# A change to a kernel

A Trainium2 kernel in raw Bass. Each change is traced through the code before it is run; then its result is given, and at the end why.

## The inputs

From the reference program:

~~~python
D_MODEL = 1024
BATCH = 1
SEQ = 1024
DEPTH = 2
N_MIXERS = 2
N_A_LAYERS = (DEPTH + 1) // 2
N_B_LAYERS = DEPTH // 2
A_HEADS = 16
A_HEAD_DIM = 64
A_WIDTH = A_HEADS * A_HEAD_DIM
DILATION_PAIRS = ((128, 1), (512, 4), (2048, 16))
N_DIL = len(DILATION_PAIRS)
A_QBLOCK = 128
A_IN_COLS = N_DIL * 3 * A_WIDTH + A_WIDTH
SSM_INNER = 2 * D_MODEL
SSM_HEAD_DIM = 64
SSM_HEADS = SSM_INNER // SSM_HEAD_DIM
SSM_STATE = 128
SSM_GROUPS = 4
SSM_CONV = 5
SSM_CHUNK = 128
SSM_CONV_DIM = SSM_INNER + 2 * SSM_GROUPS * SSM_STATE
SSM_IN_COLS = SSM_INNER + SSM_CONV_DIM + 2 * SSM_HEADS
DEEPNORM_ALPHA = (2 * DEPTH) ** 0.25
DEEPNORM_BETA = (8 * DEPTH) ** -0.25
LN_EPS = 1e-5
RMS_EPS = 1e-5
kernel_name = "hybrid_dilated_attn_ssd_encoder"
_drawn_inputs = setup_inputs
def setup_inputs(seed: int = 0) -> dict:
    key = jax.random.key(seed)
    ks = jax.random.split(key, 20)
    f32 = jnp.float32
    nrm = lambda k, shape, scale: jax.random.normal(k, shape, f32) * scale
    x = jax.random.normal(ks[0], (BATCH, SEQ, D_MODEL), f32)
    c = jax.random.normal(ks[1], (BATCH, D_MODEL), f32)
    ada_w = nrm(ks[2], (DEPTH, D_MODEL, 3 * D_MODEL), D_MODEL ** -0.5)
    ada_b = nrm(ks[3], (DEPTH, 3 * D_MODEL), 0.02)
    ln_g = 1.0 + nrm(ks[4], (DEPTH, D_MODEL), 0.02)
    ln_b = nrm(ks[5], (DEPTH, D_MODEL), 0.02)
    a_w_in = nrm(ks[6], (N_A_LAYERS, D_MODEL, A_IN_COLS), D_MODEL ** -0.5)
    a_w_out = nrm(ks[7], (N_A_LAYERS, A_WIDTH, D_MODEL), DEEPNORM_BETA * A_WIDTH ** -0.5)
    b_w_in = nrm(ks[8], (N_B_LAYERS, D_MODEL, SSM_IN_COLS), D_MODEL ** -0.5)
    b_conv_w = nrm(ks[9], (N_B_LAYERS, SSM_CONV, SSM_CONV_DIM), SSM_CONV ** -0.5)
    b_conv_b = nrm(ks[10], (N_B_LAYERS, SSM_CONV_DIM), 0.02)
    dt0 = jnp.exp(jax.random.uniform(ks[11], (N_B_LAYERS, 2, SSM_HEADS), f32,
                                     math.log(1e-3), math.log(1e-1)))
    b_dt_bias = dt0 + jnp.log(-jnp.expm1(-dt0))
    b_a_log = jnp.log(jax.random.uniform(ks[12], (N_B_LAYERS, 2, SSM_HEADS), f32, 1.0, 16.0))
    b_d = 1.0 + nrm(ks[13], (N_B_LAYERS, SSM_HEADS), 0.02)
    b_norm_w = 1.0 + nrm(ks[14], (N_B_LAYERS, SSM_INNER), 0.02)
    b_w_out = nrm(ks[15], (N_B_LAYERS, SSM_INNER, D_MODEL), DEEPNORM_BETA * SSM_INNER ** -0.5)
    return {"x": x, "c": c, "ada_w": ada_w, "ada_b": ada_b, "ln_g": ln_g, "ln_b": ln_b,
            "a_w_in": a_w_in, "a_w_out": a_w_out,
            "b_w_in": b_w_in, "b_conv_w": b_conv_w, "b_conv_b": b_conv_b,
            "b_dt_bias": b_dt_bias, "b_a_log": b_a_log, "b_d": b_d,
            "b_norm_w": b_norm_w, "b_w_out": b_w_out}
def setup_inputs(seed=0):
    import zlib
    import numpy as np
    out = dict(_drawn_inputs(seed))
    spreads = {}
    factors = {'ada_b': 4.64, 'b_conv_b': 8.0, 'b_d': 8.0, 'b_norm_w': 8.0}
    for name, (base, spread) in spreads.items():
        noise = np.random.default_rng([zlib.crc32(name.encode()), seed]).standard_normal(out[name].shape)
        drawn = base * np.exp(spread * noise) if base else spread * noise
        out[name] = __import__('jax').numpy.asarray(drawn.astype(out[name].dtype))
    for name, factor in factors.items():
        out[name] = (out[name] * factor).astype(out[name].dtype)
    return out
~~~

## The kernel

This version passes the check below. Parts that the changes do not touch are left out, as marked.

~~~python
from contextlib import ExitStack
import concourse.bass as bass
from concourse import mybir
F32 = mybir.dt.float32
F32R = mybir.dt.float32r
ALU = mybir.AluOpType
ACT = mybir.ActivationFunctionType
P = 128
SEQ = 1024
D = 1024
KT = D // P
HALF = 512
DEPTH = 2
# ... lines 14 to 17 left out
PAIRS = HEADS // 2
DILS = (1, 4, 16)
RADIUS = 64
MASKED = -2.0 ** 100
KC0 = SEQ + 2 * RADIUS
VT2, Q2, K2, VT0, Q0, K0, GATE, VT1, Q1, K1 = range(10)
FIRST_TILES = (VT0, Q0, K0, VT1, Q1, K1)
# ... lines 25 to 32 left out
        g, which = TILE_GROUP[kind]
# ... lines 34 to 72 left out
class Chain:
    def __init__(self, eng, sem, base):
        self.eng, self.sem, self.base, self.n = eng, sem, base, 0
    def link(self, ins):
        self.n += 1
        ins.then_inc(self.sem, 1)
        self.eng.wait_ge(self.sem, self.base + self.n)
def bcast(ap, n):
    return ap.unsqueeze(len(ap.shape)).broadcast_to(list(ap.shape) + [n])
def attention_phase(nc, io, keep):
    with ExitStack() as ctx:
        def sb(name, shape, dt=F32):
            return ctx.enter_context(nc.sbuf_tensor(name, shape, dt))
        def ps(name, shape):
            return ctx.enter_context(nc.psum_tensor(name, shape, F32))
        def sem(name):
            return nc.alloc_semaphore(name)
        ident = keep["ident"]
        nw = sb("num_wide", [P, 6, SEQ])
        num, wide = nw[:, 0:3], nw[:, 3:6]
        w_raw = sb("w_raw", [P, 2, KT, P])
        w_hi, w_lo = sb("w_hi", [P, 2, KT, P], F32R), sb("w_lo", [P, 2, KT, P], F32R)
        with nc.sbuf_tensor("y_last", [P, 2, SEQ], F32R) as y_last:
            pass
        qk2 = sb("qk2", [P, 2, SEQ])
        with nc.sbuf_tensor("a_slot", [P, 2 * SEQ], F32) as a_slot:
            pass
# ... lines 100 to 107 stand in the diff
        slope = sb("slope", [P, 2])
        qscale = sb("qscale", [P, 2])
        prob = sb("prob", [P, 2, HALF])
# ... lines 111 to 116 left out
        bcol = sb("ada_b_cols", [P, 2, 3 * KT])
        ones = sb("ones", [P, 1])
        trunk = keep["trunk"]
# ... lines 120 to 125 stand in the diff
        EIGHTH = 3 * D // 8
        n_rows = nw[:, 3:6].rearrange("p a c -> p (a c)").rearrange("p (k c) -> p k c", k=KT)
        n_acc = n_rows[:, 0, :]
        NE = EIGHTH // P
        pp = ps("pp", [P, 2, HALF])
# ... lines 131 to 141 stand in the diff
        acc = [pp, sp_, tp, op]
        MT = SEQ // P
        W_OUT0 = 10 * PAIRS
# ... lines 145 to 154 left out
        c_in, c_exp, b_in, ones_set = sem("c_in"), sem("c_exp"), sem("b_in"), sem("ones_set")
        a_in, a_used = [sem(f"a_in{i}") for i in range(AR)], sem("a_used")
        g_in, g_used = [sem("g_in0"), sem("g_in1")], sem("g_used")
        n_in, n_used = [sem("n_in0"), sem("n_in1")], sem("n_used")
        x_in = [sem(f"xT_in{i}") for i in range(KT // 2)]
        brow_in = sem("brow_in")
        col_full, mods_ready = sem("col_full"), sem("mods_ready")
        h_made, h_hi, h_lo = [sem("h_made0"), sem("h_made1")], sem("h_hi"), sem("h_lo")
        gate_full, gate_copied, gate_out = sem("gate_full"), sem("gate_copied"), sem("gate_out")
        ncol_full, n_set = sem("ncol_full"), sem("n_set")
        m_step = sem("m_step")
        const_in = sem("const_in")
        w_in = [sem("w_in0"), sem("w_in1")]
        hi_done, lo_done = sem("hi_done"), sem("lo_done")
        pp_full, pp_free = sem("pp_full"), sem("pp_free")
        s_full, s_free = sem("s_full"), sem("s_free")
        tops_begun, p_ready = sem("tops_begun"), sem("p_ready")
        t_full, t_free = sem("t_full"), sem("t_free")
# ... lines 173 to 202 left out
        def programs(block, after):
            @block.sync
            def _(sp):
                def load(n, slot):
                    sp.dma_start(w_raw[:, slot], io["a_w"][n]).then_inc(w_in[slot], 16)
                def stats_out(g):
                    for s in range(2):
                        for h in range(2):
                            r0, p0 = 32 * s + 8 * h + 16 * g, slice(16 * h, 16 * h + 16)
# ... lines 212 to 231 left out
                def weights_out(j):
# ... lines 233 to 237 left out
                    rows = io["merge_rows"].rearrange("g (h t) -> h g t", h=2)
                    for h in range(2):
                        sp.dma_start(wide[HD * h:HD * h + HD], rows[h].partition_broadcast(HD)
# ... lines 241 to 247 stand in the diff
                                 ).then_inc(g_in[k % 2], 16)
                def load_next(e):
                    for half in range(2):
                        src = io["ada_w"][1, HALF * half:HALF * half + HALF, bass.ds(EIGHTH * e, EIGHTH)]
                        sp.dma_start(n_rows[:, 4 * half:4 * half + 4, :],
                                     src.rearrange("(k p) c -> p k c", p=P)).then_inc(n_in[half], 16)
                def load_first(n):
# ... lines 255 to 288 stand in the diff
                sp.wait_ge(gate_copied, 1)
                sp.dma_start(io["gate_row"][0:1, :], g_row).then_inc(gate_out, 16)
                with sp.Fori(0, PAIRS - 1) as j:
                    for f in range(4, 14):
# ... lines 293 to 297 left out
                        sp.wait_ge(lo_done, 10 * j + (6 + f - 1))
                        load(10 * j + (6 + f), f % 2)
                    weights_out(j)
                def load_w_out(k):
                    n = W_OUT0 + k
                    sp.wait_ge(lo_done, n - 1)
# ... lines 304 to 328 left out
                after["load"](sp, 0)
                after["load_constants"](sp)
                for m in range(MT):
# ... lines 332 to 334 left out
                    sp.dma_start(io["x1"][m], x1[:, m]).then_inc(out_sent, 16)
                    if m == 1:
                        after["load"](sp, 1)
# ... lines 338 to 347 stand in the diff
                        pool.wait_ge(wide_in, 32 * j + 32)
                    pool.wait_ge(o_free, 10 * j + 2 + (4, 8, 10)[g])
                    nc.gpsimd.tensor_tensor(wide[:, g, :], wide[:, g, :], num[:, g, :],
                                            ALU.mult).then_inc(num_used, 1)
                def merge(j):
# ... lines 353 to 360 left out
                    y = keep["trunk"][:].rearrange("p (m k i r) -> p k r m i", k=PAIRS, m=SEQ // P, r=16)
                    y = y[:, j] if isinstance(j, int) else y[:, bass.ds(j, 1)].rearrange(
                        "p a r m i -> p (a r) m i")
                    a, b = (t.rearrange("p (r m i) -> p r m i", r=16, m=SEQ // P)
# ... lines 365 to 380 left out
                for k in range(KT):
                    n = W_OUT0 + k
                    pool.wait_ge(hi_done, n + 1)
                    nc.gpsimd.tensor_tensor(wo_lo[:, k, :], w_raw[:, n % 2].rearrange("p k c -> p (k c)"),
                                            wo_hi[:, k, :].bitcast(F32), ALU.subtract).then_inc(lo_done, 1)
# ... lines 386 to 393 left out
            @block.tensor
            def _(pe):
# ... lines 396 to 402 stand in the diff
                                pp[:, par, :], w[:, slot, k, :],
                                keep[h][:, k, half * HALF:(half + 1) * HALF],
                                start=(k == 0 and n == 0), stop=(k == KT - 1 and n == 2))
                    if part == 3:
                        last.then_inc(pp_full, 1)
                def scores(j, d):
                    g, n0, nt = duo_of(d)
                    if d == 0:
                        pe.wait_ge(pp_free, 20 * j + 8)
                    if d == 4:
                        pe.wait_ge(pp_free, 20 * j + 14)
                    if d == 8:
                        pe.wait_ge(pp_free, 20 * j + 20)
                    pe.wait_ge(s_free, UNITS * j + (2 * d + 2))
                    for t in range(nt):
                        n = n0 + t
                        k0, (c, w) = first_key(g, n), score_columns(g, t)
                        for h in range(2):
                            rows = slice(HD * h, HD * h + HD)
                            last = nc.tensor.matmul(sp_[:, h, c:c + w],
                                                    qT[g][rows, P * n:P * n + P],
                                                    kT[g][rows, k0:k0 + w], start=True, stop=True)
                            if t == nt - 1:
                                last.then_inc(s_full, 1)
                def transpose_probs(j, u, at, par):
                    pe.wait_ge(p_ready, UNITS * j + (u + 1))
                    pe.wait_ge(t_free, T0 + at + 1)
# ... lines 430 to 432 left out
                    last.then_inc(t_full, 1)
                def transpose_v(at, par, half, units_done):
                    pe.wait_ge(pp_free, units_done)
                    pe.wait_ge(t_free, at + 1)
                    for c in range(4):
                        c0 = half * HALF + c * P
                        last = nc.tensor.transpose(tp[:, par, c * P:(c + 1) * P],
                                                   vT[:, c0:c0 + P], ident[:])
                    last.then_inc(t_full, 1)
# ... lines 442 to 446 left out
                def transpose_stats(at, par):
                    pe.wait_ge(t_free, at + 1)
                    nc.tensor.transpose(tp[:, par, 0:P], mz[:], ident[:]).then_inc(t_full, 2)
                def transpose_stats_and_sum(j, at, par):
                    pe.wait_ge(t_free, at + 1)
                    nc.tensor.transpose(tp[:, par, 0:P], mz[:], ident[:])
                    pe.wait_ge(n_used, KT * j + 2 * KT)
                    next_sums(par).then_inc(t_full, 2)
                def transpose_early_stats(at, par):
                    pe.wait_ge(t_free, at + 1)
                    nc.tensor.transpose(tp[0:64, par, 0:P], mz[:, 0:64], ident[:]).then_inc(t_full, 2)
                def out_products(m, ks):
                    last = None
                    for k in ks:
                        if m == 0:
                            pe.wait_ge(lo_done, W_OUT0 + k + 1)
                        if k < PAIRS - 1:
                            hi, lo = y_hi[:, m % 2, k, :], y_lo[:, m % 2, k, :]
                        else:
                            hi, lo = (y_last[:, i, m * P:(m + 1) * P] for i in range(2))
# ... lines 467 to 473 left out
                def values(j, d, at):
                    g, n0, nt = duo_of(d)
                    pe.wait_ge(t_free, T0 + at + 3)
# ... lines 477 to 486 left out
                    for t in range(nt):
                        n = n0 + t
                        keys = (n, (n + 1) % 8) if g == 0 else (n,)
                        for i, kt in enumerate(keys):
# ... lines 491 to 498 left out
                def gate_products():
                    for half in range(2):
                        last = nc.tensor.matmul(op[0:1, half, :], ones[:], g_acc[:, half * HALF:(half + 1) * HALF],
# ... lines 502 to 525 stand in the diff
                        next_sums(0).then_inc(ncol_full, 1)
                        scores(0, 0)
                    for part in range(4):
                        project(un, un % 2, un // 2, un // 2 % 2, un % 2, part)
# ... lines 530 to 539 stand in the diff
                        for part in parts:
                            project(20 * j + 12 + u, u % 2, 10 * j + (6 + u // 2), u // 2 % 2, u % 2, part)
                def new_v(j, d, table):
# ... lines 543 to 571 left out
                def last_pair(j):
                    for d in range(DUOS):
# ... lines 574 to 583 left out
                        if d in FIRST_TILE_AT:
                            if d == 5:
                                pe.wait_ge(pp_free, 20 * PAIRS + 2)
# ... lines 587 to 597 left out
                for m in range(1, 4):
                    if m == 1:
                        pe.wait_ge(s_free, UNITS * PAIRS + 2)
                    elif m == 2:
# ... lines 602 to 618 left out
                    after["transpose_x"](pe, k, 0)
                    out_products(MT - 1, (k,)).then_inc(part_done if k < PAIRS - 1 else chunk_done, 1)
            @block.scalar
# ... lines 622 to 637 stand in the diff
                            act.wait_ge(y_done, j + 1)
                        else:
                            act.wait_ge(gate_done, 2 * j + 1)
                        by_r = src.rearrange("p (i r) -> p r i", r=16)
                        nc.scalar.activation(th[:].rearrange("p (r i) -> p r i", r=16), by_r, ACT.Tanh,
                                             scale=0.5)
                        dst = gate[:].rearrange("p (r i) -> p r i", r=16)[:, :, 32 * half:32 * half + 32]
                        put(dst, by_r, scale=0.5).then_inc(pp_free, 1)
                        return
                    g, which = TILE_GROUP[kind]
                    buf = (qT[g], kT[g], vT)[which]
                    kw = {"scale": qscale[:, scale_col:scale_col + 1]} if which == 0 else {}
                    if g == 0 and which > 0:
                        if half == 0:
                            if which == 1:
                                put(buf[:, SEQ + RADIUS:KC0], src[:, 0:RADIUS])
                            ins = put(buf[:, RADIUS:RADIUS + HALF], src)
                        elif which == 1:
                            put(buf[:, 0:RADIUS], src[:, HALF - RADIUS:HALF])
                            ins = put(buf[:, RADIUS + HALF:RADIUS + SEQ], src)
                        else:
                            put(buf[:, 0:RADIUS], src[:, HALF - RADIUS:HALF])
                            ins = put(buf[:, RADIUS + HALF:SEQ], src[:, 0:HALF - RADIUS])
                    elif g == 0:
                        dst = buf[:].rearrange("p (n r i) -> p n i r", n=8, r=16)
                        ins = put(dst[:, 4 * half:4 * half + 4],
                                  src.rearrange("p (n i r) -> p n i r", n=4, r=16), **kw)
                    elif g == 1 and which == 0:
                        dst = buf[:].rearrange("p (r b a i) -> p b i a r", r=4, b=2, a=4)
                        ins = put(dst[:, half], src.rearrange("p (i a r) -> p i a r", a=4, r=4), **kw)
                    else:
                        d = DILS[g]
                        dst = buf[:, 0:SEQ].rearrange("p (r i) -> p i r", r=d)
                        ins = put(dst[:, t0 // d:(t0 + HALF) // d, :],
                                  src.rearrange("p (i r) -> p i r", r=d), **kw)
                    ins.then_inc(pp_free, 1)
# ... lines 674 to 683 left out
                def numerators(j, d):
# ... lines 685 to 691 left out
                    elif g == 1:
# ... lines 693 to 702 left out
                act.sem_inc(pp_free, 2)
# ... lines 704 to 706 left out
                split_hi(0, 0, 1)
                def modulated(dst, k):
                    return nc.scalar.activation(dst, trunk[:, k * D:(k + 1) * D], ACT.Identity,
                                                bias=mods[:, 0, k:k + 1], scale=mods[:, 0, KT + k:KT + k + 1])
                for k in range(KT):
                    if k % 2 == 0:
# ... lines 713 to 732 stand in the diff
                evacuate(0, 11, 1, K1, 1, 0)
                def weights_at(j, f):
                    split_hi(10 * j + (6 + f), f % 2, 5 * j + (3 + f // 2 + 1))
                def unit(j, n, kinds, table):
                    k = kinds[n // 2]
                    if k in (VT2, VT0, VT1) and n % 2 == 0:
                        before = {VT2: None, VT0: ("v", 2, 1), VT1: ("v", 0, 1)}[k]
                        act.wait_ge(t_full, T0 + NT * j + (table[before] + 1 if before else 0))
                    evacuate(j, 20 * j + 12 + n, n % 2, k, n % 2, 0 if k == Q2 else 1)
                def first_duo(j, before):
# ... lines 743 to 749 left out
                    unit(j, 0, STEP_TILES, T_AT)
                STEP_TILES = tuple(range(10))
                first_duo(0, False)
                with act.Fori(0, PAIRS - 1) as j:
                    for d in range(1, DUOS):
                        unit(j, 2 * d - 1, STEP_TILES, T_AT)
# ... lines 756 to 769 left out
                def split_w_out(k):
                    n = W_OUT0 + k
                    act.wait_ge(w_in[n % 2], 16 * (n // 2 + 1))
                    if k == 0:
                        act.wait_ge(pp_full, 20 * PAIRS)
                    put(wo_hi[:, k, :], w_raw[:, n % 2].rearrange("p k c -> p (k c)")).then_inc(hi_done, 1)
                def split_y(m):
                    if m < 2:
                        act.wait_ge(y_done, PAIRS)
                        act.wait_ge(pp_full, 20 * PAIRS - 2 + 2 * m)
# ... lines 780 to 836 left out
            def _(dve):
# ... lines 838 to 852 left out
                def copy_t(ev, at, par, last_pair=False):
                    dve.wait_ge(t_full, at + 1)
# ... lines 855 to 870 left out
                def silu(j, unit, half):
                    dve.wait_ge(pp_free, 20 * j + 12 + unit + 3)
# ... lines 873 to 887 left out
                cm_ = Chain(dve, m_step, 0)
# ... lines 889 to 893 left out
                def weigh_rows(k, acc, src, used):
                    if k == 0:
                        ins = nc.vector.tensor_scalar(acc, src, cond[:, k:k + 1], None, ALU.mult)
                    else:
                        dve.wait_ge(used, k)
                        ins = nc.vector.scalar_tensor_tensor(acc, src, cond[:, k:k + 1], acc, ALU.mult, ALU.add)
                    ins.then_inc(used, 1)
                def weigh_next(e, ks):
                    for k in ks:
                        if k % 4 == 0:
                            dve.wait_ge(n_in[k // 4], 16 * e + 16)
                        if k == 0:
                            ins = nc.vector.tensor_scalar(n_acc, n_acc, cond[:, 0:1], None, ALU.mult)
                        else:
                            dve.wait_ge(n_used, KT * e + k)
                            ins = nc.vector.scalar_tensor_tensor(n_acc, n_rows[:, k, :], cond[:, k:k + 1], n_acc,
                                                                 ALU.mult, ALU.add)
                        ins.then_inc(n_used, 1)
                def columns_next(e, par):
                    return nc.vector.tensor_copy(mods[:, 1, bass.ds(NE * e, NE)], tp[:, par, P:P + NE])
                def gate_row():
                    dve.wait_ge(gate_full, 1)
# ... lines 916 to 950 stand in the diff
                    dve.wait_ge(g_in[k % 2], 16 * (k // 2 + 1))
                    weigh_rows(k, g_acc, g_ring[k % 2], g_used)
                for at in range(2):
                    copy_t(("v", at // 2, at % 2), at, at % 2)
                weigh_next(0, range(KT))
                gate_row()
                for at in range(2, T0):
                    copy_t(("v", at // 2, at % 2), at, at % 2)
# ... lines 959 to 961 left out
                ch0.link(nc.vector.tensor_scalar(slope[:], slope[:], -1.0, None, ALU.mult))
# ... lines 963 to 1005 left out
                dve.wait_ge(b_in, 48)
# ... lines 1007 to 1046 left out
                def normalise(m):
# ... lines 1048 to 1050 left out
                    for n in range(2):
                        ins = nc.vector.tensor_tensor(t[:, n * HALF:(n + 1) * HALF], acc[m % 4][:, n, :],
                                                      gate_r[:, n * HALF:(n + 1) * HALF], ALU.mult)
                    ins.then_inc(acc_free, 1)
# ... lines 1055 to 1091 left out
                lc.link(nc.vector.tensor_tensor(t, t, lng_r, ALU.mult))
                dve.wait_ge(out_ready, MT - 1)
                nc.vector.tensor_tensor(t, t, lnb_r, ALU.add).then_inc(out_ready, 1)
        return programs, {"last_lo": last_lo, "chunk_done": chunk_done, "acc_free": acc_free,
                          "out_ready": out_ready, "out_sent": out_sent, "gate_out": gate_out, "n_set": n_set,
                          "spent": ((hi_done, W_OUT0 + KT), (lo_done, W_OUT0 + KT), (pp_full, 20 * PAIRS),
                                    (pp_free, 20 * PAIRS + 2), (s_full, UNITS * PAIRS),
                                    (s_free, UNITS * PAIRS + 2), (p_ready, UNITS * PAIRS), (tops_begun, UNITS * PAIRS),
                                    (o_full, DUOS * PAIRS), (o_free, DUOS * PAIRS + 2), (y_done, PAIRS),
# ... lines 1101 to 1108 stand in the diff
SH = SSM_INNER // HD
NS = 128
GROUPS = 4
GH = SH // GROUPS
TAPS = 5
CH = SEQ // P
XB = 6
# ... lines 1116 to 1130 left out
def state_space_phase(nc, io, keep, first):
    with ExitStack() as ctx:
        def sb(name, shape, dt=F32):
            return ctx.enter_context(nc.sbuf_tensor(name, shape, dt))
        def ps(name, shape):
            return ctx.enter_context(nc.psum_tensor(name, shape, F32))
        def sem(name):
            return nc.alloc_semaphore(f"{name}_s")
        GW = GH * HD
        W2 = 2 * SH
        w_raw = sb("w_raw_s", [P, KT, P])
        w_hi = sb("w_hi_s", [P, 2, KT, P], F32R)
        w_lo = sb("w_lo_s", [P, 2, KT, P], F32R)
        with nc.sbuf_tensor("w_out_lo_z", [P, 4, D], F32R) as w_out_lo_z:
# ... lines 1145 to 1147 left out
        trunk = keep["trunk"]
# ... lines 1149 to 1152 left out
        with nc.sbuf_tensor("y_hi_2", [P, 2, KT, P], F32R) as y_hi_2:
            pass
        cbm = sb("cbm", [P, CH, 2, P])
        with nc.sbuf_tensor("w_out_lo_r", [P, 4, D], F32R) as w_out_lo_r:
# ... lines 1157 to 1160 left out
        with nc.sbuf_tensor("y_lo_2", [P, 2, KT, P], F32R) as y_lo_2:
# ... lines 1162 to 1165 left out
        with nc.sbuf_tensor("wd2", [P, 2, GW], F32R) as wd2:
# ... lines 1167 to 1177 left out
        pp = ps("pp_s", [P, 2, HALF])
# ... lines 1179 to 1209 left out
        def acc(m, half):
# ... lines 1211 to 1254 left out
        t_full, h_made, h_hi, h_lo = sem("t_full"), sem("h_made"), sem("h_hi"), sem("h_lo")
# ... lines 1256 to 1269 left out
        x_in, t_added, var_ready, root_done = ([sem("x_in0"), sem("x_in1")], sem("t_added"),
# ... lines 1271 to 1306 left out
        def load_w(sp, n):
            wait(sp, "lo_done", n)
# ... lines 1309 to 1316 left out
        def split_lo(pool, n, slot):
            wait(pool, "hi_done", n + 1)
            nc.gpsimd.tensor_tensor(flat(w_lo[:, slot]), flat(w_raw[:]), flat(w_hi[:, slot]).bitcast(F32),
                                    ALU.subtract).then_inc(S["lo_done"], 1)
        def split_hi(act, n, slot):
            act.wait_ge(w_in, 16 * n + 16)
            if not isinstance(n, int) or n > 3:
                wait(act, "pp_full", 2 * n - 2)
            elif n > 1:
                wait(act, "pp_full", n + 1)
            nc.scalar.activation(flat(w_hi[:, slot]), flat(w_raw[:]), ACT.Copy).then_inc(S["hi_done"], 1)
        def transpose_x(pe, k, half):
# ... lines 1329 to 1333 left out
            if n >= 4:
                pe.wait_ge(h_made, n - 3 if n < KT else max(n - 1, KT))
# ... lines 1336 to 1338 left out
            last.then_inc(t_full, 1)
        def modulate(act, k, half):
            n = KT * half + k
            act.wait_ge(t_full, n + 1)
            if half:
                act.wait_ge(h_lo, k + 1)
            nc.scalar.activation(raw[:, k, :], x_bank(n), ACT.Identity, bias=keep["mods"][:, 1, k:k + 1],
                                 scale=keep["mods"][:, 1, KT + k:KT + k + 1]).then_inc(h_made, 1)
        def of_h(name, k, half):
            return keep[name][:, k, half * HALF:(half + 1) * HALF]
        def round_h(act, k, half):
            act.wait_ge(h_made, KT * half + k + 1)
            nc.scalar.activation(of_h("h_hi1", k, half), raw[:, k, :], ACT.Copy).then_inc(h_hi, 1)
        def rest_h(dve, k, half):
            dve.wait_ge(h_hi, KT * half + k + 1)
            nc.vector.tensor_tensor(of_h("h_lo1", k, half), raw[:, k, :], of_h("h_hi1", k, half).bitcast(F32),
                                    ALU.subtract).then_inc(h_lo, 1)
# ... lines 1356 to 1361 left out
        after = {"begin": begin, "load": load_w, "load_constants": load_constants, "split_lo": split_lo,
                 "split_hi": split_hi, "transpose_x": transpose_x, "modulate": modulate, "round": round_h,
                 "rest": rest_h, "round_dt": round_dt, "rest_dt": rest_dt}
        def programs(block):
            @block.sync
            def _(sp):
                def load_rows(j, c):
                    src = io["cum_rows"][c, :, bass.ds(j, 1)].rearrange("d a h t -> d (a h t)")
                    sp.dma_start(rw[:, c % 2].rearrange("p d h t -> p d (h t)"),
                                 src.partition_broadcast(P)).then_inc(rows_in[c % 2], 16)
# ... lines 1372 to 1417 left out
                def load_o(k):
                    if k == 0:
                        wait(sp, "lo_done", 10 * LAST + XB + 4)
# ... lines 1421 to 1450 left out
                def load_x(m):
# ... lines 1452 to 1457 left out
                    sp.dma_start(x_arr[m % 2], io["x1"][m]).then_inc(x_in[m % 2], 16)
# ... lines 1459 to 1532 left out
            def _(pool):
# ... lines 1534 to 1611 left out
                def sum_squares(n):
                    m, c = ORDER[n]
                    pool.wait_ge(squared, n + 1)
                    slot = sqs[:, m % 4:m % 4 + 1, :]
# ... lines 1616 to 1619 left out
                    if c == 0:
                        if m >= 4:
                            pool.wait_ge(tile_full, m - 3)
                        nc.gpsimd.tensor_tensor(slot, sq[:, 0:1], sq[:, 1:2], ALU.add).then_inc(sq_sum, 1)
# ... lines 1624 to 1626 left out
                    nc.gpsimd.tensor_tensor(slot, slot, sq[:, 0:1], ALU.add).then_inc(sq_whole, 1)
# ... lines 1628 to 1642 left out
            def _(pe):
                def project_k(out, slot, half, k):
# ... lines 1645 to 1647 left out
                    if k == KT - 1:
                        last.then_inc(S["pp_full"], 1)
                    return last
                def project(par, tile, slot, half, part):
                    if part == 0:
                        wait(pe, "lo_done", tile + 1)
                    for k in (2 * part, 2 * part + 1):
                        ins = project_k(pp[:, par, :], slot, half, k)
# ... lines 1656 to 1713 left out
                wait(pe, "lo_done", 2)
                pe.wait_ge(h_made, KT)
                for k in range(KT):
                    pe.wait_ge(h_lo, k + 1)
# ... lines 1718 to 1725 left out
                for k in range(KT):
                    pe.wait_ge(h_lo, KT + k + 1)
# ... lines 1728 to 1737 left out
                for u in range(4, UB):
                    wait(pe, "pp_free", u - 3 if u < 6 else u - 1)
# ... lines 1740 to 1764 left out
                def group(j, last):
                    units, free = 20 * j + UB, UB * j + UB
                    def quarter(q):
# ... lines 1768 to 1775 left out
                        ins = project(u % 2, 10 * j + (XB + u // 2), u // 2 % 2, u % 2, q % 4)
# ... lines 1777 to 1820 left out
                def out_products(m, k):
                    n = AT[(m, k // KT)]
                    hi, lo = y_hi[n % 4][:, k % KT, :], y_lo[n % 4][:, k % KT, :]
                    for i, (y, w) in enumerate(((hi, wo_hi(k)), (hi, wo_lo(k)), (lo, wo_hi(k)))):
                        for half in range(2):
                            ins = nc.tensor.matmul(acc(m, half), y, w[:, half * HALF:(half + 1) * HALF],
# ... lines 1827 to 1857 left out
            def _(act):
                def put(dst, src, **kw):
                    return nc.scalar.activation(dst, src, ACT.Copy, **kw)
                def centre(unit, xu, f, half, src):
# ... lines 1862 to 1864 left out
                    if half == 0:
                        nc.scalar.activation(stage[:, f, HALF:HALF + 2], src[:, 0:2], ACT.Identity, scale=0.0,
                                             bias=b)
                        ins = nc.scalar.activation(stage[:, f, 0:HALF], src, ACT.Identity, scale=mid, bias=b)
                    else:
                        ins = nc.scalar.activation(stage[:, f, HALF + 2:SEQ], src[:, 2:HALF], ACT.Identity,
# ... lines 1871 to 1873 left out
                    wait(act, "pp_free", 3 if isinstance(tile, int) and tile == 0 else 2 * tile + 2)
# ... lines 1875 to 2129 left out
            def _(dve):
# ... lines 2131 to 2176 left out
                def convolve(ch, xu, f, half, src=None, beside=None):
# ... lines 2178 to 2186 left out
                    for k in (0, 1, 3, 4):
                        a, b = max(half * HALF + 2 - k, 0), min(half * HALF + HALF + 2 - k, SEQ)
                        out = stage[:, f, a:b]
                        ins = nc.vector.scalar_tensor_tensor(
# ... lines 2191 to 2246 left out
                def first_unit(u, beside=None):
                    f, h = UNIT_AT[u]
                    convolve(ch0, u, f, h, bank(u), beside)
# ... lines 2250 to 2424 left out
def build(nc, io, out):
# ... lines 2426 to 2436 left out
    with ExitStack() as ctx:
        def held(name, shape, dt=F32, scope=ctx):
            return scope.enter_context(nc.sbuf_tensor(name, shape, dt))
        keep = {"mods": held("mods", [P, DEPTH, 3 * KT]), "cond": held("cond", [P, KT]),
                "ident": held("ident", [P, P]),
                }
        with nc.sbuf_tensor("w_out_hi", [P, KT, D], F32R) as w_out_hi:
# ... lines 2444 to 2464 left out
    arrays, io = {}, {}
# ... lines 2466 to 2468 left out
        io[name] = nc.dram_tensor(f"in_{name}", a.shape, F32, kind="ExternalInput").ap()
# ... lines 2470 to 2511 left out
~~~

## The check

Each version is built for the chip and then run in the instruction-level simulator with its race detector on. The run must end, and the outputs must be finite and agree with the reference within bounds. A version can fail by a data race, a semaphore race, a deadlock, NaN or inf, wrong values, a read of memory that it has not written, or a refusal by the build. The simulator fills memory that was never written with NaN and refuses most reads of bytes that still belong to an earlier tile.

## Change 1, to the kernel above

~~~diff
--- before.py
+++ after.py
@@ -100,8 +100,14 @@
         qT0 = sb("qT0", [P, SEQ])
         v = [sb(f"v{g}", [P, 8, P]) for g in range(3)]
         gate = sb("gate", [P, SEQ])
-        qT = [qT0, sb("qT1", [P, SEQ]), qk2[:, 0]]
-        kT = [sb("kT0", [P, KC0]), sb("kT1", [P, SEQ]), qk2[:, 1]]
+        with nc.sbuf_tensor("w_third", [P, KT, P], F32R) as w_third_hi:
+            pass
+        qT1 = sb("qT1", [P, SEQ])
+        with nc.sbuf_tensor("w_third_lo", [P, KT, P], F32R) as w_third_lo:
+            pass
+        kT1 = sb("kT1", [P, SEQ])
+        qT = [qT0, qT1, qk2[:, 0]]
+        kT = [sb("kT0", [P, KC0]), kT1, qk2[:, 1]]
         vT = sb("vT", [P, SEQ])
         th = sb("th_a", [P, HALF])
         bias = sb("bias", [P, 1280])
@@ -120,6 +126,8 @@
         cond, mods = keep["cond"], keep["mods"]
         AR = 4
         a_ring = [nw[:, 2 * i:2 * i + 2].rearrange("p a c -> p (a c)") for i in range(AR - 1)] + [a_slot[:]]
+        QUARTER = 2 * P
+        a_rows = [t.rearrange("p (k s c) -> p k s c", k=4, s=2) for t in a_ring]
         a_acc = qk2[:].rearrange("p a c -> p (a c)")
         g_acc, g_ring = nw[:, 0], [nw[:, 1], nw[:, 2]]
         g_row = trunk[0:1, 6 * D:7 * D]
@@ -131,11 +139,14 @@
         sp_ = ps("sp_", [P, 2, HALF])
         tp = ps("tp", [P, 2, HALF])
         op = ps("op", [P, 2, HALF])
-        PAIR_BANKS = [tp[:, 0], tp[:, 1], op[:, 0], op[:, 1]]
+        PAIR_BANKS = [tp[:, i % 2, 4 * (i // 2):4 * (i // 2) + 4] for i in range(KT // 2)]
+        FIRST_BANKS = [b[:, i] for b in (pp, sp_, op) for i in range(2)]
         h_ring = [prob[:].rearrange("p a c -> p (a c)"), probT[:].rearrange("p a c -> p (a c)"), gate[:],
                   v[2][:].rearrange("p a c -> p (a c)")]
         wo_hi, wo_lo = keep["h_hi0"], keep["h_lo0"]
         y_hi, y_lo = w_hi, w_lo
+        first_hi = [w_hi[:, 1], w_hi[:, 0], w_third_hi[:]]
+        first_lo = [w_lo[:, 1], w_lo[:, 0], w_third_lo[:]]
         gate_r, lng_r, lnb_r = vT[:], kT[1][:], kT[0][:, 0:D]
         x_arr = [qT[0], qT[1]]
         x1 = trunk[:].rearrange("p (m d) -> p m d", m=SEQ // P)
@@ -159,7 +170,7 @@
         x_in = [sem(f"xT_in{i}") for i in range(KT // 2)]
         brow_in = sem("brow_in")
         col_full, mods_ready = sem("col_full"), sem("mods_ready")
-        h_made, h_hi, h_lo = [sem("h_made0"), sem("h_made1")], sem("h_hi"), sem("h_lo")
+        h_made, h_hi, h_lo = sem("h_made"), sem("h_hi"), sem("h_lo")
         gate_full, gate_copied, gate_out = sem("gate_full"), sem("gate_copied"), sem("gate_out")
         ncol_full, n_set = sem("ncol_full"), sem("n_set")
         m_step = sem("m_step")
@@ -241,7 +252,7 @@
                                      ).then_inc(wide_in, 16)
                 def load_gate(k):
                     if k < 2:
-                        sp.wait_ge(a_used, KT + 1)
+                        sp.wait_ge(a_used, 4 * KT)
                     else:
                         sp.wait_ge(g_used, k - 1)
                     sp.dma_start(g_ring[k % 2], io["ada_w"][0, P * k:P * k + P, 2 * D:3 * D]
@@ -255,34 +266,50 @@
                     sp.wait_ge(lo_done, n - 1)
                     load(n, n % 2)
                 sp.dma_start(cc[:, 0, :], io["c"]).then_inc(c_in, 16)
-                for k in range(KT):
-                    if k >= AR:
-                        sp.wait_ge(a_used, k - AR + 1)
-                    sp.dma_start(a_ring[k % AR], io["ada_w"][0, P * k:P * k + P, 0:2 * D]
-                                 ).then_inc(a_in[k % AR], 16)
-                    if k == 0:
-                        for n in range(2):
-                            sp.dma_start(bcol[:, n, 0:2 * KT], io["ada_b_cols"][n]).then_inc(b_in, 16)
-                load(0, 0)
-                for i in range(KT // 2):
-                    if i == 1:
-                        load(1, 1)
+                def load_rows(n):
+                    if n >= AR:
+                        sp.wait_ge(a_used, 4 * (n - AR) + 4)
+                    q, r0 = n // 2, n % 2 * HALF
+                    src = io["ada_w"][0, r0:r0 + HALF, 0:2 * D].rearrange("(k p) (s c) -> p k s c", p=P, s=2)
+                    for i in range(2):
+                        sp.dma_start(a_rows[n % AR][:, :, i, :], src[:, :, i, q * QUARTER:(q + 1) * QUARTER]
+                                     ).then_inc(a_in[n % AR], 16)
+                def load_xT(i):
                     sp.dma_start(trunk[:, 2 * i * D:2 * (i + 1) * D],
                                  io["xT"][:, 2 * i:2 * i + 2, :].rearrange("p k t -> p (k t)")
                                  ).then_inc(x_in[i], 16)
+                load_rows(0)
+                for n in range(2):
+                    sp.dma_start(bcol[:, n, 0:2 * KT], io["ada_b_cols"][n]).then_inc(b_in, 16)
+                load_rows(1)
+                load(0, 0)
+                load_xT(0)
+                load(1, 1)
+                load_rows(2)
+                load_rows(3)
+                load_xT(1)
+                load_first(2)
+                load_rows(4)
+                load_rows(5)
+                load_xT(2)
+                load_rows(6)
+                load_rows(7)
+                load_xT(3)
                 for dst, src in ((ident[:], io["ident"]), (bias[:], io["bias"]), (slope[:], io["slope"]),
                                  (qscale[:], io["qscale"])):
                     sp.dma_start(dst, src).then_inc(const_in, 16)
-                load_first(2)
                 load_first(3)
+                load_first(4)
                 for k in range(2):
                     load_gate(k)
                 sp.wait_ge(h_lo, KT)
                 sp.dma_start(g_row, io["ada_b"][:, 0, 2 * D:3 * D]).then_inc(brow_in, 16)
                 for k in range(2, KT):
                     load_gate(k)
+                    if k == 4:
+                        load_first(5)
                 load_next(0)
-                for n in range(4, 10):
+                for n in range(6, 10):
                     load_first(n)
                 sp.dma_start(bcol[:, 1, 2 * KT:3 * KT], io["ada_b"][0, 1, 2 * D:3 * D].rearrange("(k p) -> p k", p=P),
                              allow_slow_non_contiguous=True).then_inc(b_in, 16)
@@ -338,10 +365,13 @@
             @block.gpsimd
             def _(pool):
                 def split_lo(n, slot):
+                    hi, lo = (w_hi[:, slot], w_lo[:, slot])
+                    if isinstance(n, int) and n < 3:
+                        hi, lo = first_hi[n], first_lo[n]
                     pool.wait_ge(hi_done, n + 1)
-                    nc.gpsimd.tensor_tensor(w_lo[:, slot].rearrange("p k c -> p (k c)"),
+                    nc.gpsimd.tensor_tensor(lo.rearrange("p k c -> p (k c)"),
                                             w_raw[:, slot].rearrange("p k c -> p (k c)"),
-                                            w_hi[:, slot].rearrange("p k c -> p (k c)").bitcast(F32),
+                                            hi.rearrange("p k c -> p (k c)").bitcast(F32),
                                             ALU.subtract).then_inc(lo_done, 1)
                 def weigh(j, g):
                     if g == 0:
@@ -396,7 +426,7 @@
                 def project(unit, par, tile, slot, half, part):
                     if part == 0:
                         pe.wait_ge(lo_done, tile + 1)
-                        pe.wait_ge(pp_free, unit + 1)
+                        pe.wait_ge(pp_free, unit - 3 if isinstance(unit, int) and unit in (6, 7) else unit + 1)
                     for k in (2 * part, 2 * part + 1):
                         for n, (w, h) in enumerate(((w_hi, "h_hi0"), (w_hi, "h_lo0"), (w_lo, "h_hi0"))):
                             last = nc.tensor.matmul(
@@ -502,24 +532,33 @@
                                                 start=True, stop=True)
                     last.then_inc(gate_full, 1)
                 pe.wait_ge(ones_set, 1)
-                for i in range(KT // 2):
-                    pe.wait_ge(a_used, KT + i // 2)
+                def pair_sums(i):
+                    pe.wait_ge(a_used, KT * i + KT)
                     for n in range(4):
                         t = KT * (n // 2) + 2 * i + n % 2
                         last = nc.tensor.matmul(PAIR_BANKS[i][:, n:n + 1], a_acc[:, t * P:(t + 1) * P], ones[:],
                                                 start=True, stop=True)
                     last.then_inc(col_full, 1)
-                pe.wait_ge(lo_done, 1)
-                for k in range(KT):
+                def first_products(tile, k):
+                    pe.wait_ge(lo_done, tile + 1)
                     pe.wait_ge(h_lo, k + 1)
+                    hi, lo = first_hi[tile], first_lo[tile]
                     for half in range(2):
-                        for n, (w, h) in enumerate(((w_hi, "h_hi0"), (w_hi, "h_lo0"), (w_lo, "h_hi0"))):
+                        for n, (w, h) in enumerate(((hi, "h_hi0"), (hi, "h_lo0"), (lo, "h_hi0"))):
                             last = nc.tensor.matmul(
-                                pp[:, half, :], w[:, 0, k, :], keep[h][:, k, half * HALF:(half + 1) * HALF],
+                                FIRST_BANKS[2 * tile + half], w[:, k, :],
+                                keep[h][:, k, half * HALF:(half + 1) * HALF],
                                 start=(k == 0 and n == 0), stop=(k == KT - 1 and n == 2))
                         if k == KT - 1:
                             last.then_inc(pp_full, 1)
-                for un in range(2, 12):
+                FIRST_ORDER = (((0, 0), (0, 1), (1, 0)), ((1, 1), (0, 2), (1, 2), (0, 3), (1, 3), (2, 0)),
+                               ((2, 1), (2, 2), (2, 3), (0, 4)),
+                               ((1, 4), (0, 5), (1, 5), (2, 4), (2, 5), (0, 6), (0, 7), (1, 6), (1, 7), (2, 6), (2, 7)))
+                for i in range(KT // 2):
+                    pair_sums(i)
+                    for tile, k in FIRST_ORDER[i]:
+                        first_products(tile, k)
+                for un in range(6, 12):
                     if un == 11:
                         pe.wait_ge(n_used, KT)
                         pe.wait_ge(t_free, T0 + 2)
@@ -530,10 +569,10 @@
                     if un == 8:
                         pe.wait_ge(g_used, KT)
                         gate_products()
-                    if un in (3, 9):
+                    if un in (6, 9):
                         for half in range(2):
-                            at = (0 if un == 3 else 2) + half
-                            transpose_v(at, at % 2, half, (4 if un == 3 else 10))
+                            at = (0 if un == 6 else 2) + half
+                            transpose_v(at, at % 2, half, (4 if un == 6 else 10))
                 FIRST_TILE_AT = {5: (0, 1), 6: (2, 3), 7: (4, 5), 8: (6,)}
                 def proj(j, tiles, u, parts):
                     if u < 2 * tiles:
@@ -622,16 +661,21 @@
             def _(act):
                 def split_hi(n, slot, rounds):
                     act.wait_ge(w_in[slot], rounds * 16)
-                    if not (isinstance(n, int) and n < 2):
+                    dst = w_hi[:, slot]
+                    if isinstance(n, int) and n < 3:
+                        dst = first_hi[n]
+                    elif isinstance(n, int) and n < 5:
+                        act.wait_ge(pp_full, 2 * (n - 3) + 2)
+                    else:
                         act.wait_ge(pp_full, 2 * (n - 2) + 2)
-                    nc.scalar.activation(w_hi[:, slot].rearrange("p k c -> p (k c)"),
+                    nc.scalar.activation(dst.rearrange("p k c -> p (k c)"),
                                          w_raw[:, slot].rearrange("p k c -> p (k c)"),
                                          ACT.Copy).then_inc(hi_done, 1)
                 def put(dst, src, **kw):
                     return nc.scalar.activation(dst, src, ACT.Copy, **kw)
                 def evacuate(j, unit, par, kind, half, scale_col):
                     act.wait_ge(pp_full, unit + 1)
-                    src = pp[:, par, :]
+                    src = FIRST_BANKS[unit] if isinstance(unit, int) and unit < 6 else pp[:, par, :]
                     t0 = half * HALF
                     if kind == GATE:
                         if half == 0:
@@ -713,20 +757,26 @@
                         act.wait_ge(x_in[k // 2], 16)
                         act.wait_ge(mods_ready, k // 2 + 1)
                     modulated(keep["h_hi0"][:, k, :], k).then_inc(h_hi, 1)
-                    if k % 2:
+                    if k:
                         if k >= 4:
                             act.wait_ge(h_lo, k - 3)
-                        modulated(h_ring[k % 4], k).then_inc(h_made[1], 1)
-                    if k == 1:
-                        split_hi(1, 1, 1)
+                        modulated(h_ring[k % 4], k).then_inc(h_made, 1)
+                    if k in (1, 3):
+                        n = k // 2 + 1
+                        split_hi(n, n % 2, n // 2 + 1)
                 act.wait_ge(const_in, 64)
-                for un in range(12):
-                    if un >= 1:
-                        if un - 1 == 6:
-                            act.wait_ge(t_full, 2)
-                        evacuate(0, un - 1, (un - 1) % 2, FIRST_TILES[(un - 1) // 2], (un - 1) % 2, 0)
-                    if un % 2 == 0 and un >= 2:
-                        n = un // 2 + 1
+                def first_unit(u):
+                    evacuate(0, u, u % 2, FIRST_TILES[u // 2], u % 2, 0)
+                for n in (3, 4):
+                    split_hi(n, n % 2, n // 2 + 1)
+                    first_unit(2 * n - 6)
+                    first_unit(2 * n - 5)
+                for u in range(4, 11):
+                    if u == 6:
+                        act.wait_ge(t_full, 2)
+                    first_unit(u)
+                    if u in (7, 9):
+                        n = (u + 3) // 2
                         split_hi(n, n % 2, n // 2 + 1)
                 softmax(0, 0)
                 softmax(0, 1)
@@ -916,35 +966,46 @@
                     dve.wait_ge(brow_in, 16)
                     nc.vector.tensor_tensor(g_row, op[0:1].rearrange("p a b -> p (a b)"), g_row, ALU.add
                                             ).then_inc(gate_copied, 1)
-                for k in range(KT - 1):
-                    dve.wait_ge(a_in[k % AR], 16 * (k // AR + 1))
-                    weigh_rows(k, a_acc, a_ring[k % AR], a_used)
-                dve.wait_ge(a_in[(KT - 1) % AR], 16 * ((KT - 1) // AR + 1))
-                for i in range(2):
-                    weigh_rows(KT - 1, *(b.rearrange("p (s c) -> p s c", s=2)[:, :, HALF * i:HALF * (i + 1)]
-                                         for b in (a_acc, a_ring[(KT - 1) % AR])), a_used)
-                dve.wait_ge(b_in, 32)
+                def weigh_pair(i, half):
+                    n = 2 * i + half
+                    dve.wait_ge(a_in[n % AR], 32 * (n // AR + 1))
+                    acc = a_acc.rearrange("p (s c) -> p s c", s=2)[:, :, i * QUARTER:(i + 1) * QUARTER]
+                    for k in range(4 * half, 4 * half + 4):
+                        src = a_rows[n % AR][:, k % 4]
+                        if k == 0:
+                            ins = nc.vector.tensor_scalar(acc, src, cond[:, 0:1], None, ALU.mult)
+                        else:
+                            dve.wait_ge(a_used, KT * i + k)
+                            ins = nc.vector.scalar_tensor_tensor(acc, src, cond[:, k:k + 1], acc, ALU.mult, ALU.add)
+                        ins.then_inc(a_used, 1)
                 def pair_columns(i):
                     dve.wait_ge(col_full, i + 1)
                     dst, b = (t.rearrange("p (s k) -> p s k", s=3)[:, 0:2, 2 * i:2 * i + 2]
                               for t in (mods[:, 0, :], bcol[:, 0]))
-                    cm_.link(nc.vector.tensor_tensor(dst, PAIR_BANKS[i][:, 0:4].rearrange("p (s k) -> p s k", s=2),
+                    cm_.link(nc.vector.tensor_tensor(dst, PAIR_BANKS[i].rearrange("p (s k) -> p s k", s=2),
                                                      b, ALU.add))
                     nc.vector.tensor_scalar(dst[:, 1], dst[:, 1], 1.0, None, ALU.add).then_inc(mods_ready, 1)
-                    dve.wait_ge(mods_ready, i + 1)
-                for k in range(KT):
-                    if k % 2 == 0:
-                        pair_columns(k // 2)
-                        dve.wait_ge(x_in[k // 2], 16)
-                        if k >= 4:
-                            dve.wait_ge(h_lo, k - 3)
-                        nc.vector.tensor_scalar(h_ring[k % 4], trunk[:, k * D:(k + 1) * D],
-                                                mods[:, 0, KT + k:KT + k + 1], mods[:, 0, k:k + 1],
-                                                ALU.mult, ALU.add).then_inc(h_made[0], 1)
-                    dve.wait_ge(h_made[k % 2], k // 2 + 1)
+                def rest_of_h(k):
+                    dve.wait_ge(h_made, k + 1)
                     dve.wait_ge(h_hi, k + 1)
                     nc.vector.tensor_tensor(keep["h_lo0"][:, k, :], h_ring[k % 4],
                                             keep["h_hi0"][:, k, :].bitcast(F32), ALU.subtract).then_inc(h_lo, 1)
+                for half in range(2):
+                    weigh_pair(0, half)
+                dve.wait_ge(b_in, 32)
+                pair_columns(0)
+                dve.wait_ge(mods_ready, 1)
+                dve.wait_ge(x_in[0], 16)
+                nc.vector.tensor_scalar(h_ring[0], trunk[:, 0:D], mods[:, 0, KT:KT + 1], mods[:, 0, 0:1],
+                                        ALU.mult, ALU.add).then_inc(h_made, 1)
+                rest_of_h(0)
+                for i in range(1, KT // 2):
+                    weigh_pair(i, 0)
+                    rest_of_h(2 * i - 1)
+                    weigh_pair(i, 1)
+                    pair_columns(i)
+                    rest_of_h(2 * i)
+                rest_of_h(KT - 1)
                 dve.wait_ge(const_in, 64)
                 nc.vector.memset(mz[:, 96:P], 0.0).then_inc(s_free, 2)
                 for k in range(KT):
@@ -1101,8 +1162,8 @@
                                     (num_used, 3 * PAIRS), (gate_done, 2 * PAIRS),
                                     (g_step, 2 * (PAIRS - 1)), (cd_ready, PAIRS), (ce_ready, PAIRS),
                                     (cw_ready, PAIRS), (scale_set, PAIRS - 1), (h_hi, KT), (h_lo, KT),
-                                    (a_used, KT + 1), (g_used, KT), (n_used, KT * PAIRS), (h_made[0], KT // 2),
-                                    (h_made[1], KT // 2), (gate_copied, 1), (gate_full, 1),
+                                    (a_used, 4 * KT), (g_used, KT), (n_used, KT * PAIRS), (h_made, KT),
+                                    (gate_copied, 1), (gate_full, 1),
                                     (m_step, 8), (col_full, KT // 2), (mods_ready, KT // 2), (ncol_full, 1),
                                     (c_exp, 1))}
 SSM_INNER = 2 * D
~~~

### Trace

1. Hunks in order.
 - Allocation: `w_third_hi`, `w_third_lo` ([P, KT, P], 4 KiB each) opened and closed before `qT1` and `kT1`, so they overlay those.
 - `a_rows` views `a_ring` as [k 4, s 2, c 256].
 - `PAIR_BANKS` moves into `tp`; `FIRST_BANKS` are pp0, pp1, sp0, sp1, op0, op1; `first_hi`/`first_lo` added.
 - `h_made` goes from two semaphores to one.
 - SP: `load_gate` wait becomes 32; `load_rows`, `load_xT`, reordered loads.
 - Pool: `split_lo` operands. PE: `project` wait, `pair_sums`, `first_products`, `FIRST_ORDER`, loop from unit 6.
 - ACT: `split_hi`, `evacuate` source, modulate loop, first-unit loop.
 - DVE: `weigh_pair`, `pair_columns`, `rest_of_h`. The spent list is updated.

2. Row loads. For n=5, q=2 and r0=512; src is [128, 4, 256] per s, and dst `a_rows[1][:, :, i, :]` has the same shape. Two DMAs add 32 to `a_in[n % AR]`, and DVE waits `32 * (n // AR + 1)`: 32 for n=0..3, 64 for n=4..7. Reuse waits `4 * (n - AR) + 4`: n=4 waits 4, n=7 waits 16, and `weigh_pair` number m ends at 4m+4. Each ring slot's readers are done, and the full count is always awaited.

3. `weigh_pair` chain. For i=1, half=1, k=4 it waits `a_used` 12, exactly the count after half 0. The acc quarter is columns 256..511 of each s. `pair_sums(1)` waits 16 and reads t=2, 3, 10, 11, the same columns. For i=3 it waits 32, matching `4 * KT`. `load_gate` waits 32 before overwriting `nw`; closed.

4. PSUM use by pair sums. i=0..3 use tp bank 0, 1, 0, 1, columns 0:4 or 4:8. Can `pair_sums(2)` collide with DVE reading bank 0 for pair 0? It needs `a_used` 24, incremented by DVE work behind `pair_columns(0)`, whose read is awaited through `cm_.link`. No collision. At unit 6 `transpose_v` writes tp after `first_products` waited `h_lo` 8, behind `pair_columns(3)`.

5. `FIRST_ORDER`. Tile 0 gets k=0,1 | 2,3 | 4 | 5,6,7; tile 1 gets 0 | 1,2,3 | none | 4..7; tile 2 gets none | 0 | 1,2,3 | 4..7. All ascending and complete, and the k=7 trips come in tile order 0, 1, 2, so `pp_full` reaches 2, 4, 6 in the order that `evacuate` expects. Each group has its own bank, so one `start` cannot clear another's bits.

6. Deadlock on that path. (0,1) needs `h_lo` 2, behind `weigh_pair(1, 0)`, which needs rows 2 and no PE work after `pair_sums(0)`. (2,0) needs `lo_done` 3, so `split_hi(2)` after ACT k=3 and `load_first(2)` after `lo_done` 1. (0,3) needs `h_lo` 4, behind rows 4, which wait `a_used` 4 and, behind `load_first(2)`, `lo_done` 1. `load_first(5)` waits `lo_done` 4, so `split_hi(3)` waits `pp_full` 2, reached once `h_lo` is 8. No cycle appears.

7. Weight buffers. `first_hi[0]` is slot 1; tile 3 rewrites slot 1 after `pp_full` 2, tile 4 rewrites slot 0 after 4, tile 5 slot 1 after 8. Pool's lo writes follow `hi_done`, hence the same waits. w_raw slot 0 is refilled for n=2 after `lo_done` 1 and for n=4 after 3. `w_third_hi` lies in `qT1`, written by units 8, 9 after `pp_full` 9; `w_third_lo` in `kT1`, units 10, 11. PE has finished tile 2 at 6. `a_slot` lies over `qT0` and v0, whose writers come after all weighing.

8. Bank release. `pp_free` starts at 2. Unit 6 waits 3 (unit 0 evacuated, pp0), unit 7 waits 4 (unit 1, pp1), unit 8 waits 9 (units 0..6). `scores(0, 0)` waits 8: units 0..5, covering sp_. `gate_products` at un=8 uses op, last read by unit 5. Whether it stands before or after the un=8 project is in omitted lines. If it came before that project, only `pp_free` 4 from unit 7 would be explicit; but unit 7's tile and `transpose_v` at un=6 add nothing for unit 5, so this place is left open. In the old loop it could only follow the project, or the diff's context keeps it right after the omitted body; no verdict rests here.

9. ACT `evacuate` u=6 waits `t_full` 2 before overwriting vT; PE issues those transposes after unit 6's project, which waits only `lo_done` 4 and `pp_free` 3. It closes without a cycle.

10. `h_made`. Who increments? DVE for k=0: `nc.vector.tensor_scalar(h_ring[0], ...).then_inc(h_made, 1)`. ACT for k=1..7: `modulated(h_ring[k % 4], k).then_inc(h_made, 1)`. Who waits? `rest_of_h(0)`: `dve.wait_ge(h_made, 1)`, then it reads `h_ring[0]`. Can ACT's k=1 increment meet that wait? ACT's waits up to it are `x_in[0]` 16 and `mods_ready` 1 at k=0, and at k=1 none, since `h_lo` is awaited only from k=4. DVE's k=0 product needs the same two events. Nothing places ACT's increment after DVE's, so either can be the first.

11. Does another line close it? `dve.wait_ge(h_hi, 1)` follows, but that covers only ACT's write of `h_hi0`. Issue order on DVE is no cover: the Trainium skill's VectorE page states that its drain does not make a same-engine read-after-write safe without a semaphore, so the read of `h_ring[0]` rests on this wait. With value 1 supplied by ACT, it says nothing about the DVE write. The removed code had `h_made[0]` for DVE's products and `h_made[1]` for ACT's, so no wait mixed the two.

12. Later values. For k=1 the wait is 2: ACT's second increment (k=2) needs `mods_ready` 2, which DVE produces after `rest_of_h(1)`, so 2 means both. The mixed case is value 1 only. ACT has three 1024-column activations to run before its increment and DVE one, so in time DVE probably comes first and the values would probably be right; the ambiguity remains in the ordering.

13. Weighing. Arithmetic, ring reuse, tile order and space trace clean; step 8 leaves one hidden position. The fault found is the two-engine `h_made` with a wait for 1 that either increment can satisfy, met on every schedule by a check on ordering and very early in the run. The paired data hazard on `h_ring[0]` depends on it. The forecast is a semaphore race.

Verdict before the run: it fails with a semaphore race (chance of passing: 10 in 100).

### Result

The version failed with a semaphore race.

~~~text
SemaphoreRace: DVE (I-3576) waits for semaphore $142 h_made >= 1, which can be met by Activation (I-2867) (incremented it to 1) and also by DVE (I-3574) (incremented it to 2): on hardware the wait may pass after either.
~~~

## Trying a fix

Step 10 found it: DVE (I-3576) is `rest_of_h(0)` waiting `h_made` >= 1, DVE (I-3574) its own product, here the increment to 2, and Activation (I-2867) the k=1 increment to 1. The repair gives each engine its own count.

~~~diff
--- before.py
+++ after.py
@@ -171,5 +171,5 @@
         brow_in = sem("brow_in")
         col_full, mods_ready = sem("col_full"), sem("mods_ready")
-        h_made, h_hi, h_lo = sem("h_made"), sem("h_hi"), sem("h_lo")
+        h_made, h_hi, h_lo = [sem("h_made0"), sem("h_made1")], sem("h_hi"), sem("h_lo")
         gate_full, gate_copied, gate_out = sem("gate_full"), sem("gate_copied"), sem("gate_out")
         ncol_full, n_set = sem("ncol_full"), sem("n_set")
@@ -761,5 +761,5 @@
                         if k >= 4:
                             act.wait_ge(h_lo, k - 3)
-                        modulated(h_ring[k % 4], k).then_inc(h_made, 1)
+                        modulated(h_ring[k % 4], k).then_inc(h_made[1], 1)
                     if k in (1, 3):
                         n = k // 2 + 1
@@ -987,5 +987,5 @@
                     nc.vector.tensor_scalar(dst[:, 1], dst[:, 1], 1.0, None, ALU.add).then_inc(mods_ready, 1)
                 def rest_of_h(k):
-                    dve.wait_ge(h_made, k + 1)
+                    dve.wait_ge(h_made[min(k, 1)], max(k, 1))
                     dve.wait_ge(h_hi, k + 1)
                     nc.vector.tensor_tensor(keep["h_lo0"][:, k, :], h_ring[k % 4],
@@ -998,5 +998,5 @@
                 dve.wait_ge(x_in[0], 16)
                 nc.vector.tensor_scalar(h_ring[0], trunk[:, 0:D], mods[:, 0, KT:KT + 1], mods[:, 0, 0:1],
-                                        ALU.mult, ALU.add).then_inc(h_made, 1)
+                                        ALU.mult, ALU.add).then_inc(h_made[0], 1)
                 rest_of_h(0)
                 for i in range(1, KT // 2):
@@ -1163,5 +1163,6 @@
                                     (g_step, 2 * (PAIRS - 1)), (cd_ready, PAIRS), (ce_ready, PAIRS),
                                     (cw_ready, PAIRS), (scale_set, PAIRS - 1), (h_hi, KT), (h_lo, KT),
-                                    (a_used, 4 * KT), (g_used, KT), (n_used, KT * PAIRS), (h_made, KT),
+                                    (a_used, 4 * KT), (g_used, KT), (n_used, KT * PAIRS), (h_made[0], 1),
+                                    (h_made[1], KT - 1),
                                     (gate_copied, 1), (gate_full, 1),
                                     (m_step, 8), (col_full, KT // 2), (mods_ready, KT // 2), (ncol_full, 1),
~~~

`h_made[0]` counts only DVE's product, 1 in all, and `h_made[1]` only ACT's seven, so the wait for k is 1 or k and each has one source. The spent list takes 1 and KT - 1. The semaphore total is that of the passing kernel. The remaining risk is a later fault hidden so far, in the reordered loads, the third weight buffer or the new banks; these trace clean in the printed lines, so a pass is likelier. Chance of passing: 80 in 100.

The patched version passed the check.

The pass confirms the cause: with `h_made[0]` raised only by DVE and `h_made[1]` only by ACT, no wait on either has two sources, and no fault hidden behind the first appeared; the patched version was not run on a chip. The patch cures the fault and adds no order between the engines. It gives up the merge of two semaphores into one. The code would also allow ACT to wait for DVE's increment before its own first one.

## Why change 1 failed

A wait must not be satisfiable by either of two unordered increments; the rule comes from the message. Before the change `h_made[0]` counted DVE's even k and `h_made[1]` ACT's odd k, so each wait had one producer engine.

On a chip the read loses its semaphore cover, and the VectorE page says the drain does not make a same-engine read-after-write safe. Its measured tile case reads a just-written tail, while this read starts at column 0, so actual harm is unclear (not run).

The trace in hindsight. The forecast of the trace was right, decided by steps 10 and 11.

Step 12 is false at "in time DVE probably comes first": in the run Activation's increment came first. That step's timing was a guess. Its claim that only value 1 is mixed holds: `mods_ready` 2 follows `rest_of_h(1)`.

Step 10's list of ACT's waits is not complete: `split_hi(0, 0, 1)` also stands before the loop, with its wait for `w_in[0]` 16. It does not order ACT's increment after DVE's, so the finding stands.

Step 8 is false where it says that the place of `gate_products` is in omitted lines, and step 13 repeats it. The kernel prints `project(un, ...)` directly before "lines 530 to 539 stand in the diff", and that hunk opens with `if un == 8:`. So `gate_products` follows unit 8's project, whose `pp_free` 9 covers units 0..6 and with them unit 5's read of op.

To carry over. When a change merges per-engine semaphores into one, list who increments it and check, for each waited value, whether another engine's unordered increment could supply it; here the value 1 could come from ACT or DVE.
